# A change to a kernel

A Trainium2 kernel in raw Bass for eight cores. Each change is traced through the code before it is run; then its result is given, and at the end why.

## The inputs

From the reference program:

~~~python
D_MODEL = 1024
BATCH = 1
SEQ = 512
DEPTH = 1
N_META = 16
CHUNK = 64
PAD = CHUNK - N_META
M_HEADS = 4
R_HEADS = 4
HEAD_DIM = D_MODEL // (M_HEADS + R_HEADS)
M_WIDTH = M_HEADS * HEAD_DIM
R_WIDTH = R_HEADS * HEAD_DIM
MIX_WIDTH = M_WIDTH + R_WIDTH
PROJ_WIDTH = 4 * M_WIDTH + 4 * R_WIDTH + 2 * M_HEADS
PEER_HEADS = 8
PEER_KEYS = 128
PEER_EXPERTS = PEER_KEYS * PEER_KEYS
PEER_TOPK = 16
PEER_QDIM = 256
PEER_TOKEN_BLOCK = 256
ROPE_BASE = 10000.0
EPS = 1e-6
kernel_name = "hymba_mlstm_retnet_peer_block"
F32 = jnp.float32
_drawn_inputs = setup_inputs
def setup_inputs(seed: int = 0) -> dict:
    key = jax.random.key(seed)
    ks = jax.random.split(key, 16)
    nrm = jax.random.normal
    x = nrm(ks[0], (BATCH, SEQ, D_MODEL), F32)
    meta_tokens = nrm(ks[1], (N_META, D_MODEL), F32)
    norm1_w = 1.0 + 0.01 * nrm(ks[2], (DEPTH, D_MODEL), F32)
    w_in = nrm(ks[3], (DEPTH, D_MODEL, PROJ_WIDTH), F32) * D_MODEL ** -0.5
    i_bias = 0.1 * nrm(ks[4], (DEPTH, M_HEADS), F32)
    f_bias = jnp.linspace(3.0, 6.0, M_HEADS, dtype=F32)[None, :] + 0.01 * nrm(ks[5], (DEPTH, M_HEADS), F32)
    gate_bias = jnp.concatenate([i_bias, f_bias], axis=-1)
    m_norm_w = 1.0 + 0.01 * nrm(ks[6], (DEPTH, M_WIDTH), F32)
    r_norm_w = 1.0 + 0.01 * nrm(ks[7], (DEPTH, R_WIDTH), F32)
    w_out = nrm(ks[8], (DEPTH, MIX_WIDTH, D_MODEL), F32) * MIX_WIDTH ** -0.5
    norm2_w = 1.0 + 0.01 * nrm(ks[9], (DEPTH, D_MODEL), F32)
    peer_w_query = nrm(ks[10], (DEPTH, D_MODEL, PEER_HEADS * PEER_QDIM), F32) * D_MODEL ** -0.5
    peer_sub_keys = nrm(ks[11], (DEPTH, 2, PEER_KEYS, PEER_QDIM // 2), F32) * (PEER_QDIM // 2) ** -0.5
    peer_w_down = nrm(ks[12], (DEPTH, PEER_EXPERTS, D_MODEL), F32) * D_MODEL ** -0.5
    peer_w_up = nrm(ks[13], (DEPTH, PEER_EXPERTS, D_MODEL), F32) * PEER_HEADS ** -0.5
    final_norm_w = 1.0 + 0.01 * nrm(ks[14], (D_MODEL,), F32)
    return {"x": x, "meta_tokens": meta_tokens, "norm1_w": norm1_w, "w_in": w_in,
            "gate_bias": gate_bias, "m_norm_w": m_norm_w, "r_norm_w": r_norm_w, "w_out": w_out,
            "norm2_w": norm2_w, "peer_w_query": peer_w_query, "peer_sub_keys": peer_sub_keys,
            "peer_w_down": peer_w_down, "peer_w_up": peer_w_up, "final_norm_w": final_norm_w}
def setup_inputs(seed=0):
    import zlib
    import numpy as np
    out = dict(_drawn_inputs(seed))
    spreads = {}
    factors = {'m_norm_w': 23.843, 'r_norm_w': 41.726, 'norm2_w': 21.29, 'final_norm_w': 33.123}
    for name, (base, spread) in spreads.items():
        noise = np.random.default_rng([zlib.crc32(name.encode()), seed]).standard_normal(out[name].shape)
        drawn = base * np.exp(spread * noise) if base else spread * noise
        out[name] = __import__('jax').numpy.asarray(drawn.astype(out[name].dtype))
    for name, factor in factors.items():
        out[name] = (out[name] * factor).astype(out[name].dtype)
    return out
~~~

## The kernel

This version passes the check below. Parts that the changes do not touch are left out, as marked.

~~~python
import math
from contextlib import ExitStack
import concourse.bass as bass
from concourse import mybir
F32 = mybir.dt.float32
F32R = mybir.dt.float32r
F16 = mybir.dt.float16
BF16 = mybir.dt.bfloat16
U32 = mybir.dt.uint32
ALU = mybir.AluOpType
ACT = mybir.ActivationFunctionType
AX = mybir.AxisListType
CORES = 8
P = 128
D = 1024
KD = D // P
SEQ = 512
META = 16
PAD = 16
TOK = PAD + META + SEQ
NQ = SEQ // CORES
MH, RH = 4, 4
NH = MH + RH
HQ = MH * NQ
PH = 8
PAIRS = PH // 2
TOPK = 16
# ... lines 28 to 30 left out
SCALE = P ** -0.5
SMALL = 32
ROWS = [SMALL, P, P, P, P]
KT = len(ROWS)
T0 = [sum(ROWS[:t]) for t in range(KT)]
assert T0[-1] + ROWS[-1] == TOK
OWN = slice(TOK - NQ, TOK)
OWN0 = TOK - NQ - T0[-1]
# ... lines 39 to 46 stand in the diff
G_ROWS = 2 * F_ROW
G_FIRST = TOK // 2
RING = 8
B_Q = 0
B_KM = B_Q + KD + 1
B_KR_LAST = B_KM + MH
B_KR = [B_KM - 1] + list(range(B_KR_LAST, B_KR_LAST + RH - 1))
B_O = B_KR_LAST + RH - 1
B_V = B_O + KD
B_WO = B_V + NH
B_PQ = B_WO + NH
B_END = B_PQ + 4 * PAIRS
# ... lines 59 to 72 stand in the diff
def blocks_used(b):
    return b + 1 if b < B_KM else b if b < B_KR_LAST else b + 1 - RH
def ring_use(b):
# ... lines 76 to 81 left out
def mixer_peer_kernel(nc, x_keys, x_own_in, w_blocks, w_gates, gate_bias, head_gain_in, gain1_in, gain2_in, final_gain,
                      keys_in, consts_in, gate_consts, rope_in, ret_in, w_experts, out):
    ctx = ExitStack()
    with ctx:
        def sb(name, shape, dt=F32, scope=ctx):
            return scope.enter_context(nc.sbuf_tensor(name, shape, dt))
        def sem(name):
            return ctx.enter_context(nc.semaphore(name))
        def share_place(name, *groups):
            made, most = [], 0
            for group in groups:
                with ExitStack() as region:
                    made += [sb(n, shape, dt, region) for n, shape, dt in group]
                most = max(most, sum(math.prod(shape[1:]) * (2 if dt in (F16, BF16) else 4) for n, shape, dt in group))
            sb(name, [P, -(-most // 4)])
            return made
        raw = sb("raw", [P, RING, D])
        ident = sb("ident", [P, P])
        one_row = sb("one_row", [1, P])
        consts = sb("consts", [P, C_END])
# ... lines 102 to 105 left out
        xt_h, xt_l, wv = share_place("xt_place", [("xt_h", [P, KD, TOK], F32R), ("xt_l", [P, KD, TOK], F32R)],
# ... lines 107 to 110 left out
        with ExitStack() as mixer_rows:
            xn_h = sb("xn_h", [P, KT, D], F32R, mixer_rows)
            xn_l = sb("xn_l", [P, KT, D], F32R, mixer_rows)
            with ExitStack() as region:
                xf = sb("xf", [P, KT, D], scope=region)
                gain_row = sb("gain_row", [1, D], scope=region)
                junk = sb("junk", [P, D], scope=region)
                wg = sb("wg", [P, KD, G_ROWS], scope=region)
                wg_split = sb("wg_split", [P, KD, 2, G_ROWS], F32R, region)
            with ExitStack() as region:
                krot = sb("krot", [P, 2, TOK], scope=region)
# ... lines 122 to 128 stand in the diff
                pm_l = sb("pm_l", [P, KT, HQ], F32R, region)
        with ExitStack() as region:
            rows = sb("rows", [P, GRING, 2, D], scope=region)
# ... lines 132 to 137 left out
        qp_h, qp_l, paT, gmask, diag, junk2, query_rows, qx, sc = share_place(
# ... lines 139 to 149 left out
        eidx = sb("eidx", [P, PAIRS, TOPK], U32)
        dist = sb("dist", [P, PAIRS, TOPK])
        expd = sb("expd", [P, PAIRS, TOPK])
        den = sb("den", [P, PAIRS, 2])
# ... lines 154 to 174 stand in the diff
        hstat = sb("hstat", [P, 2, 4, 2])
        rden = sb("rden", [P, 2])
        ps = ctx.enter_context(nc.psum_tensor("ps", [P, 8, 512], F32))
        x_loaded = [sem(f"x_loaded{t}") for t in range(KT)]
        w_loaded = [sem(f"w_loaded{u}") for u in range(RING)]
        gathered = [sem(f"gathered{s}") for s in range(GRING)]
        first_loaded, wg_loaded, const_loaded, rope_loaded, table_loaded = (
            sem(n) for n in ("first_loaded", "wg_loaded", "const_loaded", "rope_loaded", "table_loaded"))
        res_loaded, stored = sem("res_loaded"), sem("stored")
        ident_ready, gain_spread = sem("ident_ready"), sem("gain_spread")
        pq_loaded = [sem(f"pq_loaded{i}") for i in range(PAIRS)]
        q_rows_ready, q_tr = sem("q_rows_ready"), sem("q_tr")
        wv_loaded = [sem(f"wv_loaded{g}") for g in range(2)]
# ... lines 188 to 199 stand in the diff
        y_done = sem("y_done")
        query_read, q_turned, doubled, hg_doubled = (sem(n) for n in ("query_read", "q_turned", "doubled", "hg_doubled"))
        best_routed, qx_ready, sc_done, sc_ready, sc_used = (sem(n) for n in ("best_routed", "qx_ready", "sc_done", "sc_ready", "sc_used"))
        dist_ready, exp_ready, routed, dotted, gated, diag_ready, added = (
            sem(n) for n in ("dist_ready", "exp_ready", "routed", "dotted", "gated", "diag_ready", "added"))
        h_squared, h_summed, y_squared, y_summed, f_r, f_dve = (
            sem(n) for n in ("h_squared", "h_summed", "y_squared", "y_summed", "f_r", "f_dve"))
        block = ctx.enter_context(nc.Block())
        def per_head(ap):
            return ap.rearrange("p (h q) -> p h q", q=NQ)
# ... lines 210 to 215 left out
        def tile_cols(t):
            return slice(T0[t], T0[t] + ROWS[t])
# ... lines 218 to 223 left out
        def pair(j):
            return slice(j * P, (j + 1) * P)
        def token_half(n):
            return xt2[:, 2 * n:2 * n + 2, :, :].rearrange("p j a q -> p (j a q)"), ps[:, 1 + 2 * n, 0:2 * P]
        def turned_query(i, half):
            at = (2 + i % 2) * P
            return ps[:, 2 + half, at:at + P]
# ... lines 231 to 236 stand in the diff
        def _(sp):
            def load_block(b):
                n = ring_use(b)
                if n >= RING:
                    before = RINGED[n - RING]
                    if before in B_KR:
                        sp.wait_ge(k_lo, B_KR.index(before) + 1)
# ... lines 244 to 264 left out
            sp.dma_start(consts[:, :], consts_in).then_inc(const_loaded, 16)
            sp.dma_start(gconst[:, :], gate_consts).then_inc(const_loaded, 16)
            for b in range(B_KM, B_KR_LAST):
                load_block(b)
# ... lines 269 to 275 stand in the diff
            for b in range(B_O + 1, B_V):
                load_block(b)
            sp.wait_ge(k_done, RH)
            for h in range(NH):
                sp.dma_start(wv[:, h, :], w_blocks[B_V + h, :, :]).then_inc(wv_loaded[h // MH], 16)
            sp.dma_start(h_res[:, :], x_own_in).then_inc(res_loaded, 16)
            sp.dma_start(gain2[:, :], gain2_in).then_inc(res_loaded, 16)
            sp.dma_start(fgain[:, :], final_gain).then_inc(res_loaded, 16)
            for b in range(B_WO, B_PQ):
                load_block(b)
# ... lines 286 to 293 stand in the diff
            sp.wait_ge(pa_done, 2 * (KD // 2))
            load_queries(1)
            sp.wait_ge(w_used, blocks_used(B_WO - 1))
            load_queries(3)
            sp.wait_ge(f_dve, 1)
            sp.dma_start(out[:, 0:512], hg[0:NQ, 0:512]).then_inc(stored, 16)
            sp.wait_ge(stored, 32)
        @block.gpsimd
        def _(pool):
            def split_low(h):
                pool.wait_ge(k_hi, h + 1)
                nc.gpsimd.tensor_tensor(wk_l[:, h % 2, :], raw[:, ring_use(B_KR[h]) % RING, :], wk_h[:, h % 2, :].bitcast(F32),
                                        ALU.subtract).then_inc(k_lo, 1)
            nc.gpsimd.memset(one_row[:, :], 1.0).then_inc(ident_ready, 1)
            nc.gpsimd.memset(ident[:, :], 1.0).then_inc(ident_ready, 1)
            for n, way in enumerate((1, -1)):
                pool.wait_ge(ident_ready, n + 2)
                nc.gpsimd.affine_select(out=ident[:, :], in_=ident[:, :], compare_op=ALU.is_ge, fill=0.0, base=0,
# ... lines 312 to 323 stand in the diff
                i, k = divmod(n, TOPK)
                if n == 0:
                    pool.wait_ge(best_routed, 1)
# ... lines 327 to 336 left out
        def _(act):
            own = [0]
            def link(ins):
                own[0] += 1
                ins.then_inc(act_step, 1)
                act.wait_ge(act_step, own[0])
# ... lines 343 to 356 left out
            def high_rows(n):
                t = NORM_OF[n]
                act.wait_ge(nt_xn, n + 1)
                if t == 0:
                    nc.scalar.copy(xn_h[SECOND_ROWS, t, :], xf[FIRST_ROWS, t, :])
                nc.scalar.copy(xn_h[0:ROWS[t], t, :], xf[0:ROWS[t], t, :]).then_inc(xn_hi, 1)
            def split_high(h):
                b = ring_use(B_KR[h])
                act.wait_ge(w_loaded[b % RING], 16 * (b // RING + 1))
                if h >= 2:
                    act.wait_ge(k_done, h - 1)
                nc.scalar.copy(wk_h[:, h % 2, :], raw[:, b % RING, :]).then_inc(k_hi, 1)
# ... lines 369 to 379 left out
            high_xt(2)
            token_rstd(4)
            high_xt(3)
            act.wait_ge(wg_loaded, 32)
            nc.scalar.copy(wg_split[:, :, 0, :], wg[:, :, :]).then_inc(wg_hi, 1)
            high_xt(4)
            act.wait_ge(w_used, KD)
            nc.scalar.copy(q_rows, ps[:, 4, :]).then_inc(q_rows_ready, 1)
            split_high(0)
# ... lines 389 to 415 stand in the diff
                nc.scalar.copy(*weighted_bank(g, b)).then_inc(pa_ready, 1)
            def head_rstd(g):
                act.wait_ge(mean_ready, g + 1)
                for j in range(2):
                    last = nc.scalar.activation(hsq[:, g, pair(j)], hx[:, g, pair(j)], ACT.Square, bias=hstat[:, g, 1, j:j + 1],
                                                accum_out=hstat[:, g, 2, j:j + 1])
                link(last)
                link(nc.scalar.activation(hstat[:, g, 2, :], hstat[:, g, 2, :], ACT.Ln, bias=EPS, scale=1.0 / P))
                nc.scalar.activation(hstat[:, g, 3, :], hstat[:, g, 2, :], ACT.Exp, scale=-0.5).then_inc(hr_ready, 1)
# ... lines 425 to 447 stand in the diff
                act.wait_ge(w_used, blocks_used(B_PQ + 4 * i + 3))
                nc.scalar.copy(query_rows[:, i % 2, :], ps[:, 4 + i % 2, 0:2 * P]).then_inc(query_read, 1)
                for half in range(2):
                    act.wait_ge(q_turned, 2 * i + half + 1)
                    nc.scalar.copy(qx[:, i % 2, half * P:(half + 1) * P], turned_query(i, half)).then_inc(qx_ready, 1)
# ... lines 453 to 501 left out
        def _(dve):
# ... lines 503 to 508 left out
            def link(ins):
                step(ins)
                behind()
# ... lines 512 to 533 left out
            low_xt(2)
            norm_rows(4)
            low_xt(3)
            dve.wait_ge(wg_hi, 1)
            nc.vector.tensor_tensor(wg_split[:, :, 1, :], wg[:, :, :], wg_split[:, :, 0, :].bitcast(F32), ALU.subtract).then_inc(wg_lo, 1)
            low_xt(4)
            gi, gf, gt, one = (g_rows[:, n, :] for n in range(4))
            live = gconst[:, 0:TOK]
            dve.wait_ge(g_mm, 1)
            dve.wait_ge(const_loaded, 32)
            g_parts = ((slice(0, G_FIRST), 6), (slice(G_FIRST, TOK), 7))
            for dst, bank in g_parts:
                for gate, row in ((gf, F_ROW), (gi, 0)):
                    part = slice(row, row + MH)
                    last = nc.vector.tensor_scalar(gate[:, dst], ps[part, bank, 0:dst.stop - dst.start], gb[part, :], None, ALU.add)
            link(last)
            for dst, bank in g_parts:
                for gate, row in ((gf, F_ROW), (gi, 0)):
                    part = slice(G_ROWS + row, G_ROWS + row + MH)
                    last = nc.vector.tensor_tensor(gate[:, dst], gate[:, dst], ps[part, bank, 0:dst.stop - dst.start], ALU.add)
            link(last)
            nc.vector.scalar_tensor_tensor(gt, gf, -1.0, gf, ALU.mult, ALU.min).then_inc(g_an, 1)
            link(nc.vector.memset(one, 1.0))
            dve.wait_ge(g_ln, 1)
            link(nc.vector.scalar_tensor_tensor(gf, gf, 0.0, gt, ALU.min, ALU.subtract))
            link(nc.vector.tensor_tensor(gf, gf, live, ALU.mult))
            link(nc.vector.tensor_tensor_scan(gt, one, gf, 0.0, ALU.mult, ALU.add))
# ... lines 561 to 567 stand in the diff
                dve.wait_ge(qp_hi, b + 1)
                nc.vector.tensor_tensor(two_tiles(qp_l, b), ps[:, QP_BANK + b, :], two_tiles(qp_h, b).bitcast(F32), ALU.subtract).then_inc(qp_lo, 1)
            def turn_keys(h):
# ... lines 571 to 579 stand in the diff
                link(nc.vector.tensor_tensor(halves(krot[:, slot, :]), src, halves(rope[:, 0, :]), ALU.mult))
# ... lines 581 to 600 stand in the diff
            for src, dst in ((high, low), (low, high)):
                nc.vector.tensor_tensor(per_head(tmp[dst, 0, :]), per_head(qT[src, 1, :]),
                                        rope[src, 1, OWN].unsqueeze(1).broadcast_to([P // 2, RH, NQ]), ALU.mult)
# ... lines 604 to 621 stand in the diff
                    values = ps[:, V_BANK[g], pair(j)]
                    scale, by = (rden[:, j:j + 1], og[:, 0, pair(j)]) if g == 0 else (1.0, consts[:, C_ONE:C_ONE + P])
                    last = nc.vector.scalar_tensor_tensor(hx[:, g, pair(j)], values, scale, by, ALU.mult, ALU.mult, accum_out=hstat[:, g, 0, j:j + 1])
                link(last)
                nc.vector.tensor_scalar(hstat[:, g, 1, :], hstat[:, g, 0, :], -1.0 / P, None, ALU.mult).then_inc(mean_ready, 1)
                dve.wait_ge(mean_ready, g + 1)
                for j in range(2):
                    scale = head_gain[:, 0, pair(j)] if g == 0 else og[:, 1, pair(j)]
                    last = nc.vector.scalar_tensor_tensor(tmp[:, g, pair(j)], hx[:, g, pair(j)], hstat[:, g, 1, j:j + 1], scale, ALU.add, ALU.mult)
                step(last)
            def head_outputs(g):
                dve.wait_ge(hr_ready, g + 1)
# ... lines 634 to 660 stand in the diff
            head_outputs(1)
            dve.wait_ge(res_loaded, 48)
            dve.wait_ge(w_used, blocks_used(B_PQ - 1))
            for half in range(2):
                cols = slice(half * 2 * P, (half + 1) * 2 * P)
                nc.vector.tensor_tensor(h_gained[:, cols], ps[:, 0, cols], gain2[:, cols], ALU.mult).then_inc(hg_ready, 1)
# ... lines 667 to 752 left out
        def _(pe):
            def three(out_ap, stat, mov, first=True, last=True):
                for i, (s_, m_) in enumerate(((stat[0], mov[0]), (stat[0], mov[1]), (stat[1], mov[0]))):
                    ins = nc.tensor.matmul(out_ap, s_, m_, start=first and i == 0, stop=last and i == 2)
                return ins
# ... lines 758 to 768 left out
            def own_columns_times(b0, bank, ks):
                for k in ks:
                    w = block_of(b0 + k)
                    for half in range(2):
                        ins = nc.tensor.matmul(column_tile(bank, half), xq[:, k, :], w[:, half * 512:(half + 1) * 512], start=k == 0, stop=k == KD - 1)
                    ins.then_inc(w_used, 1)
# ... lines 775 to 803 left out
            pe.wait_ge(wg_lo, 1)
            pe.wait_ge(nt_lo, KT)
            for bank, cols in ((6, slice(0, G_FIRST)), (7, slice(G_FIRST, TOK))):
                for k in range(KD):
                    for n, part in enumerate((xt_h, xt_l)):
# ... lines 809 to 825 stand in the diff
            ins.then_inc(q_tr, 1)
            retention_keys(0)
# ... lines 828 to 887 stand in the diff
                        pe.wait_ge(*before[k])
                    w = slice(k * P, (k + 1) * P)
                    at = (k % 2) * HQ
                    out_ap = ps[:, PX_BANKS[g][k // 2], at:at + HQ]
                    nc.tensor.matmul(out_ap, xn_h[STACK, 0, w], p_h[STACK, 0, :], start=True, stop=False)
                    for t in range(1, KT):
                        ins = three(out_ap, (xn_h[:, t, w], xn_l[:, t, w]), (p_h[:, t, :], p_l[:, t, :]), False, t == KT - 1)
                    if k % 2 == 1:
                        ins.then_inc(pa_done, 1)
# ... lines 897 to 907 left out
            def turn_heads(g):
                pe.wait_ge(yn_ready, g + 1)
                for j in range(2):
                    ins = nc.tensor.transpose(ps[:, Y_BANK, g * HQ + j * P:g * HQ + (j + 1) * P], tmp[:, g, pair(j)], ident[:, :])
                ins.then_inc(y_tr, 1)
            def residual(bank):
                for half in range(2):
# ... lines 915 to 930 stand in the diff
            turn_heads(0)
            pe.wait_ge(res_loaded, 48)
            residual(0)
# ... lines 934 to 976 left out
            for half in range(2):
                part = slice(half * NQ, (half + 1) * NQ)
# ... lines 979 to 987 left out
            for n in range(PAIRS * TOPK):
                last = n == PAIRS * TOPK - 1
# ... lines 990 to 995 left out
            nc.tensor.matmul(ps[:, 7, 0:1], consts[:, C_MASK:C_MASK + 2 * NQ], sums[:, KT + 2:KT + 3], start=True, stop=True).then_inc(y_summed, 1)
def shape_constants(np):
    f32 = np.float32
    consts = np.zeros((P, C_END), f32)
    half = P // 2
    consts[:, C_ONE:C_ONE + P] = 1.0
# ... lines 1002 to 1013 stand in the diff
        front = PAD + NQ * (CORES - 1 - c)
        g = np.zeros((MH, TOK + MH * P), f32)
        g[:, front:TOK] = 1.0
        for h in range(MH):
            g[h, TOK + h * P:TOK + (h + 1) * P] = 1.0
        gate_consts.append(g)
        pos = (np.arange(TOK) - front).astype(f32)
        ang = np.tile((pos[None, :] * inv[:, None]).astype(f32).astype(np.float64), (2, 1))
# ... lines 1022 to 1028 stand in the diff
    import concourse.bacc as bacc
    from concourse.bass_utils import run_bass_kernel_spmd
    def columns(w):
        w = np.asarray(w)
# ... lines 1033 to 1040 left out
    part = [w_in0[:, n * MH * P:(n + 1) * MH * P] for n in range(8)]
# ... lines 1042 to 1047 left out
    consts, ret, gate_consts, rope = shape_constants(np)
# ... lines 1049 to 1079 left out
~~~

## The check

Each version is built for the chip and then run in the instruction-level simulator with its race detector on. The run must end, and the outputs must be finite and agree with the reference within bounds. A version can fail by a data race, a semaphore race, a deadlock, NaN or inf, wrong values, a read of memory that it has not written, or a refusal by the build. The simulator fills memory that was never written with NaN and refuses most reads of bytes that still belong to an earlier tile. The race detector takes semaphore waits and drains, with what follows from them, as order. Queue order serves between TensorE's matmuls and transposes, except in the row-tile case below; on another engine it does not order a compute instruction's write after an earlier compute instruction's read, whatever the distance. It also counts as data races, when nothing orders them, two engines on one PSUM bank and 32-partition quadrant, reads included; two matmuls from different row tiles of one tiling mode into one bank and quadrant; and two Pool instructions in which different Q7 cores both read or both write the same 16 partitions, the cores being counted from each operand's start partition. A wait on an engine's compute instruction covers its earlier compute instructions. Most reads of SBUF or PSUM bytes last written under another tensor's name are refused, padding included.

## Change 1, to the kernel above

~~~diff
--- before.py
+++ after.py
@@ -39,8 +39,12 @@
 FIRST_ROWS, SECOND_ROWS, THIRD_ROWS = (slice(n * SMALL, (n + 1) * SMALL) for n in range(3))
 STACK = slice(0, 3 * SMALL)
 BIG = slice(1, KT)
-S_AT = [(7, 0), (4, 0), (4, HQ), (5, 0), (5, HQ)]
-S_ORDER = [1, 2, 3, 4, 0]
+S_BANK = [4, 6]
+U_BANK = [0, 2]
+OWN_AT = 288
+R_BANK = [4, 0]
+TURN_BANK = 6
+TURN_SMALL = 4
 KHALF = TOK // 2
 NORM_OF = [KT - 1] + list(range(KT - 1))
 F_ROW = 32
@@ -59,14 +63,15 @@
 C_ONE = 0
 C_MASK = P
 C_IOTA = C_MASK + 2 * NQ
-C_END = C_IOTA + TOPK
+C_PAST = C_IOTA + TOPK
+C_END = C_PAST + NQ
 GRING = 9
 DRING = 4
 QP_BANK = 4
-PX_BANKS = [[0, 1, 2, 3], [4, 5, 7, 3]]
-O_BANK = 6
+PX_BANKS = [[2, 3, 0, 1], [5, 7, 6, 4]]
+O_BANK = 5
 V_BANK = [2, 1]
-Y_BANK = 6
+Y_BANK = 3
 PQ_SLOT = [14, 10]
 def gather_at(i, k):
     return i * TOPK + k
@@ -122,7 +127,7 @@
                 pr_h = sb("pr_h", [P, KT, HQ], F32R, region)
                 pr_l = sb("pr_l", [P, KT, HQ], F32R, region)
                 kshift = sb("kshift", [P, 2, TOK], scope=region)
-                prob = sb("prob", [P, KT, HQ], scope=region)
+                prob = sb("prob", [P, 2, TOK], scope=region)
                 with ExitStack() as inner:
                     g_rows = sb("g_rows", [MH, 4, TOK], scope=inner)
                 pm_h = sb("pm_h", [P, KT, HQ], F32R, region)
@@ -154,21 +159,21 @@
         dots = sb("dots", [P, PAIRS, TOPK])
         acts = sb("acts", [P, PAIRS, TOPK])
         gates = sb("gates", [P, PAIRS, TOPK])
-        gconst, ret, sc_rest, cand, cand_rest, eq, pick = share_place(
-            "ret_place", [("gconst", [MH, TOK + MH * P], F32)], [("ret", [P, KT, HQ], F32)],
+        gconst, sc_rest, cand, cand_rest, eq, pick = share_place(
+            "gconst_place", [("gconst", [MH, TOK + MH * P], F32)],
             [("sc_rest", [P, 2, NKEY], F32), ("cand", [P, TOPK, TOPK], F32), ("cand_rest", [P, TOPK * TOPK], F32),
              ("eq", [P, 2, 2 * TOP8, TOPK], F16), ("pick", [P, 2, 2 * TOP8, TOPK], F16)])
         rope, xt2, y = share_place("rope_place", [("rope", [P, 2, TOK], F32)], [("xt2", [P, KD // 2, 2, NQ], F32), ("y", [P, NH, NQ], F32)])
         xq = sb("xq", [P, KD, NQ])
-        ones_r = sb("ones_r", [P, P], F32R)
+        ret = sb("ret", [P, 2, TOK])
         gb = sb("gb", [G_ROWS, 1])
         own_rows = sb("own_rows", [MH, 2, NQ])
-        u_col = sb("u_col", [P, KT, MH])
+        own_col = sb("own_col", [P, 4])
         qT = sb("qT", [P, 2, HQ])
         qrot = sb("qrot", [P, HQ])
         tmp = sb("tmp", [P, 2, HQ])
-        floor_bc = sb("floor_bc", [P, HQ])
-        hden = sb("hden", [P, HQ])
+        hsum = sb("hsum", [P, 2])
+        hden = sb("hden", [P, 2])
         og = sb("og", [P, 2, HQ])
         hx = sb("hx", [P, 2, HQ])
         hsq = sb("hsq", [P, 2, HQ])
@@ -188,12 +193,12 @@
         w_used, k_hi, k_lo, k_done, k_turned = (sem(n) for n in ("w_used", "k_hi", "k_lo", "k_done", "k_turned"))
         act_step, dve_step = sem("act_step"), sem("dve_step")
         nt_r, nt_xn, nt_tr, nt_hi, nt_lo, own_xn, own_tr, xq_act, xq_dve, xn_hi, xn_split = (sem(n) for n in ("nt_r", "nt_xn", "nt_tr", "nt_hi", "nt_lo", "own_xn", "own_tr", "xq_act", "xq_dve", "xn_hi", "xn_split"))
-        wg_hi, wg_lo, g_mm, g_an, g_ln, g_u, g_fl, bc_done = (sem(n) for n in ("wg_hi", "wg_lo", "g_mm", "g_an", "g_ln", "g_u", "g_fl", "bc_done"))
-        ones_ready, d_pre, d_exp, d_mask, floor_ready = (sem(n) for n in ("ones_ready", "d_pre", "d_exp", "d_mask", "floor_ready"))
+        wg_hi, wg_lo, g_mm, g_an, g_ln, g_u = (sem(n) for n in ("wg_hi", "wg_lo", "g_mm", "g_an", "g_ln", "g_u"))
+        u_done, d_exp, floor_ready, qr_done, qr_ready = (sem(n) for n in ("u_done", "d_exp", "floor_ready", "qr_done", "qr_ready"))
         q_ready, qp_done, qp_hi, qp_lo, rot_ready = (sem(n) for n in ("q_ready", "qp_done", "qp_hi", "qp_lo", "rot_ready"))
-        s_done, p_ready, p_hi, p_lo, sr_done, pr_ready, pr_hi, pr_lo = (sem(n) for n in ("s_done", "p_ready", "p_hi", "p_lo", "sr_done", "pr_ready", "pr_hi", "pr_lo"))
-        den_done, den_read, den_ready, den_turned, pa_done, pa_ready = (
-            sem(n) for n in ("den_done", "den_read", "den_ready", "den_turned", "pa_done", "pa_ready"))
+        s_done, p_ready, p_turned, p_hi, p_lo, sr_done, pr_ready, pr_turned, pr_hi, pr_lo = (
+            sem(n) for n in ("s_done", "p_ready", "p_turned", "p_hi", "p_lo", "sr_done", "pr_ready", "pr_turned", "pr_hi", "pr_lo"))
+        pa_done, pa_ready = sem("pa_done"), sem("pa_ready")
         o_ready, mean_ready, hr_ready, yn_ready, y_tr, y_ready = (
             sem(n) for n in ("o_ready", "mean_ready", "hr_ready", "yn_ready", "y_tr", "y_ready"))
         hg_ready, h_ready, n2_tr, xt2_first, xt2_second = (sem(n) for n in ("hg_ready", "h_ready", "n2_tr", "xt2_first", "xt2_second"))
@@ -231,6 +236,13 @@
         def column_tile(bank, half):
             return ps[half * NQ:(half + 1) * NQ, bank, :]
         q_rows = hx[:, :, :].rearrange("p g n -> p (g n)")
+        query_part = [ap[:, :, :].rearrange("p g n -> p (g n)") for ap in (hx, tmp, hsq, og)]
+        def halves(ap):
+            return ap.rearrange("p (c n) -> p c n", c=2)
+        def both(bank):
+            return ps[:, bank:bank + 2, 0:KHALF]
+        turned_big = ps[:, TURN_BANK:TURN_BANK + 2, :].rearrange("p b (t n) -> p (b t) n", n=HQ)
+        turned_small = ps[FIRST_ROWS, TURN_SMALL, 0:HQ]
         def two_tiles(ap, b):
             return ap[:, 2 * b:2 * b + 2, :].rearrange("p k n -> p (k n)")
         @block.sync
@@ -269,7 +281,6 @@
             sp.dma_start(rope[:, :, :], rope_in).then_inc(rope_loaded, 16)
             for b in range(B_KR_LAST, B_O + 1):
                 load_block(b)
-            sp.wait_ge(bc_done, 1)
             sp.dma_start(ret[:, :, :], ret_in).then_inc(table_loaded, 16)
             sp.dma_start(head_gain[:, :, :], head_gain_in).then_inc(table_loaded, 16)
             sp.dma_start(keys_t[:, :, :], keys_in).then_inc(table_loaded, 16)
@@ -286,8 +297,7 @@
             def load_queries(i):
                 for n in range(4):
                     sp.dma_start(query_place(i)[:, n, :], w_blocks[B_PQ + 4 * i + n, :, :]).then_inc(pq_loaded[i], 16)
-            sp.wait_ge(den_done, 1)
-            sp.wait_ge(pr_lo, 2)
+            sp.wait_ge(pa_done, KD // 2)
             load_queries(0)
             sp.wait_ge(w_used, blocks_used(B_V + MH - 1))
             load_queries(2)
@@ -312,12 +322,6 @@
                                         pattern=[[way, P]], channel_multiplier=-way).then_inc(ident_ready, 1)
             split_low(0)
             split_low(1)
-            pool.wait_ge(const_loaded, 32)
-            nc.gpsimd.tensor_copy(ones_r[:, :], consts[:, C_ONE:C_ONE + P]).then_inc(ones_ready, 1)
-            pool.wait_ge(d_exp, 2)
-            last = prob[:, KT - 1, :]
-            nc.gpsimd.affine_select(out=per_head(last), in_=per_head(last), compare_op=ALU.is_ge, fill=0.0, base=OWN0,
-                                    pattern=[[0, MH], [1, NQ]], channel_multiplier=-1).then_inc(d_mask, 1)
             split_low(2)
             split_low(3)
             for n in range(PAIRS * TOPK):
@@ -389,27 +393,33 @@
             high_rows(0)
             act.wait_ge(q_tr, 1)
             nc.scalar.copy(qT[:, :, :].rearrange("p g (h q) -> p h g q", q=NQ), ps[:, 5, :].rearrange("p (h g q) -> p h g q", g=2, q=NQ)).then_inc(q_ready, 1)
-            for n in range(1, KT):
-                high_rows(n)
+            split_high(1)
+            high_rows(1)
+            high_rows(2)
             act.wait_ge(g_an, 1)
             link(nc.scalar.activation(g_rows[:, 2, :], g_rows[:, 2, :], ACT.Exp))
             nc.scalar.activation(g_rows[:, 2, :], g_rows[:, 2, :], ACT.Ln, bias=1.0).then_inc(g_ln, 1)
-            split_high(1)
+            for b in range(4):
+                act.wait_ge(qr_done, b + 1)
+                nc.scalar.copy(query_part[b], ps[:, QP_BANK + b, :]).then_inc(qr_ready, 1)
+            high_rows(3)
+            high_rows(4)
             for b in range(4):
                 high_qp(b)
-            act.wait_ge(g_u, 1)
-            nc.scalar.activation(own_rows[:, 1, :], own_rows[:, 1, :], ACT.Exp, scale=-1.0).then_inc(g_fl, 1)
-            act.wait_ge(bc_done, 1)
-            nc.scalar.copy(floor_bc[:, :], ps[:, 6, HQ:2 * HQ]).then_inc(floor_ready, 1)
-            act.wait_ge(d_pre, 1)
-            nc.scalar.activation(prob[:, BIG, :], prob[:, BIG, :], ACT.Exp, scale=-1.0).then_inc(d_exp, 1)
-            nc.scalar.activation(prob[FIRST_ROWS, 0, :], prob[FIRST_ROWS, 0, :], ACT.Exp, scale=-1.0).then_inc(d_exp, 1)
-            def high_probs(dst, ready, done):
-                act.wait_ge(ready, 1)
-                nc.scalar.copy(dst[:, BIG, :], prob[:, BIG, :]).then_inc(done, 1)
-                act.wait_ge(ready, 2)
+            split_high(2)
+            def decay(j):
+                act.wait_ge(u_done, j + 1)
+                nc.scalar.activation(halves(prob[:, j, :]), both(U_BANK[j]), ACT.Exp, bias=own_col[:, j:j + 1]).then_inc(d_exp, 1)
+            act.wait_ge(u_done, 1)
+            link(nc.scalar.copy(own_col[:, 0:2], ps[:, 1, OWN_AT:OWN_AT + 2]))
+            decay(0)
+            nc.scalar.activation(own_col[:, 2:4], ps[:, 1, OWN_AT + 2:OWN_AT + 4], ACT.Exp, scale=-1.0).then_inc(floor_ready, 1)
+            decay(1)
+            def high_probs(dst, turned, done):
+                act.wait_ge(turned, 1)
+                nc.scalar.copy(dst[:, BIG, :], turned_big).then_inc(done, 1)
                 for part in (THIRD_ROWS, FIRST_ROWS):
-                    ins = nc.scalar.copy(dst[part, 0, :], prob[FIRST_ROWS, 0, :])
+                    ins = nc.scalar.copy(dst[part, 0, :], turned_small)
                 ins.then_inc(done, 1)
             def read_weighted(g, b):
                 act.wait_ge(pa_done, 4 * g + b + 1)
@@ -425,23 +435,22 @@
             def read_heads(g):
                 act.wait_ge(y_tr, g + 1)
                 nc.scalar.copy(y[:, g * MH:(g + 1) * MH, :].rearrange("p h q -> p (h q)"), ps[:, Y_BANK, g * HQ:(g + 1) * HQ]).then_inc(y_ready, 1)
-            split_high(2)
-            high_probs(pm_h, p_ready, p_hi)
             split_high(3)
+            high_probs(pm_h, p_turned, p_hi)
             act.wait_ge(w_used, blocks_used(B_V - 1))
             nc.scalar.activation(og[:, :, :].rearrange("p g n -> p (g n)"), ps[:, O_BANK, :], ACT.Exp, scale=-1.0)
             nc.scalar.copy(tmp[:, 1, :], ps[:, O_BANK, HQ:2 * HQ]).then_inc(o_ready, 1)
-            high_probs(pr_h, pr_ready, pr_hi)
-            for b in range(KD // 2):
-                read_weighted(0, b)
-            act.wait_ge(den_done, 1)
-            nc.scalar.activation(hden[:, :], ps[:, 0, 0:HQ], ACT.Abs).then_inc(den_read, 1)
+            read_weighted(0, 0)
+            read_weighted(0, 1)
+            high_probs(pr_h, pr_turned, pr_hi)
+            read_weighted(0, 2)
+            read_weighted(0, 3)
             read_weighted(1, 0)
             head_rstd(0)
             read_weighted(1, 1)
-            read_heads(0)
             read_weighted(1, 2)
             read_weighted(1, 3)
+            read_heads(0)
             head_rstd(1)
             read_heads(1)
             def read_query(i):
@@ -561,7 +570,7 @@
             link(nc.vector.tensor_tensor(gi, gi, gt, ALU.subtract))
             link(nc.vector.tensor_tensor(gi, gi, live, ALU.mult))
             link(nc.vector.tensor_tensor_scan(gf, one, gi, 0.0, ALU.mult, ALU.max))
-            nc.vector.tensor_copy(own_rows[:, 0, :], gf[:, OWN])
+            nc.vector.tensor_scalar(own_rows[:, 0, :], gf[:, OWN], -1.0, None, ALU.mult)
             nc.vector.tensor_tensor(own_rows[:, 1, :], gf[:, OWN], gt[:, OWN], ALU.add).then_inc(g_u, 1)
             low, high = slice(0, P // 2), slice(P // 2, P)
             def low_qp(b):
@@ -571,9 +580,7 @@
                 slot = h % 2
                 dve.wait_ge(k_done, h + 1)
                 if h >= 2:
-                    dve.wait_ge(sr_done, h - 1)
-                def halves(ap):
-                    return ap.rearrange("p (c n) -> p c n", c=2)
+                    dve.wait_ge(sr_done, 1)
                 src = ps[:, 2 * slot:2 * slot + 2, 0:KHALF]
                 for a, b in ((high, low), (low, high)):
                     nc.vector.tensor_tensor(halves(kshift[b, slot, :]), src[a], halves(rope[a, 1, :]), ALU.mult)
@@ -581,20 +588,11 @@
                 nc.vector.tensor_tensor(krot[:, slot, :], krot[:, slot, :], kshift[:, slot, :], ALU.add).then_inc(k_turned, 1)
             for b in range(4):
                 low_qp(b)
-            for n, t in enumerate(NORM_OF):
-                r = ROWS[t]
+            def low_tokens(n):
+                t = NORM_OF[n]
                 dve.wait_ge(xn_hi, n + 1)
                 low_rows = xn_h[THIRD_ROWS, t, :] if t == 0 else xn_l[:, t, :]
-                nc.vector.tensor_tensor(low_rows, xf[0:r, t, :], xn_h[0:r, t, :].bitcast(F32), ALU.subtract).then_inc(xn_split, 1)
-            dve.wait_ge(floor_ready, 1)
-            nc.vector.tensor_copy(u_col[FIRST_ROWS, 0, :], ps[FIRST_ROWS, 7, HQ:HQ + MH])
-            link(nc.vector.tensor_copy(u_col[:, BIG, :].rearrange("p t h -> p (t h)"), ps[:, 7, HQ + MH:HQ + KT * MH]))
-            dve.wait_ge(xn_split, KT)
-            for t in range(KT):
-                r = ROWS[t]
-                last = nc.vector.tensor_tensor(per_head(prob[0:r, t, :]), per_head(ps[0:r, 6, 0:HQ]),
-                                               u_col[0:r, t, :].unsqueeze(2).broadcast_to([r, MH, NQ]), ALU.subtract)
-            last.then_inc(d_pre, 1)
+                nc.vector.tensor_tensor(low_rows, xf[0:ROWS[t], t, :], xn_h[0:ROWS[t], t, :].bitcast(F32), ALU.subtract).then_inc(xn_split, 1)
             dve.wait_ge(rope_loaded, 16)
             turn_keys(0)
             dve.wait_ge(q_ready, 1)
@@ -604,18 +602,21 @@
             link(nc.vector.tensor_tensor(per_head(qrot[:, :]), per_head(qT[:, 1, :]), rope[:, 0, OWN].unsqueeze(1).broadcast_to([P, RH, NQ]), ALU.mult))
             nc.vector.tensor_tensor(qrot[:, :], qrot[:, :], tmp[:, 0, :], ALU.add).then_inc(rot_ready, 1)
             turn_keys(1)
-            def weigh_scores(weights, ready):
-                for t in S_ORDER:
-                    bank, at = S_AT[t]
-                    r = ROWS[t]
-                    ins = nc.vector.scalar_tensor_tensor(prob[0:r, t, :], ps[0:r, bank, at:at + HQ], SCALE, weights[0:r, t, :], ALU.mult, ALU.mult)
-                    if t in (KT - 1, 0):
-                        ins.then_inc(ready, 1)
+            past = consts[:, C_PAST:C_PAST + NQ]
+            def weigh_memory(j):
+                dve.wait_ge(d_exp, j + 1)
+                link(nc.vector.tensor_tensor(prob[:, j, OWN], prob[:, j, OWN], past, ALU.mult))
+                dve.wait_ge(s_done, j + 1)
+                nc.vector.scalar_tensor_tensor(halves(prob[:, j, :]), both(S_BANK[j]), SCALE, halves(prob[:, j, :]), ALU.mult, ALU.mult,
+                                               accum_out=hsum[:, j:j + 1]).then_inc(p_ready, 1)
+            def weigh_retention(j):
+                dve.wait_ge(sr_done, j + 1)
+                nc.vector.scalar_tensor_tensor(halves(ret[:, j, :]), both(R_BANK[j]), SCALE, halves(ret[:, j, :]), ALU.mult, ALU.mult).then_inc(pr_ready, 1)
             def low_probs(dst_h, dst_l, done_h, done_l):
                 dve.wait_ge(done_h, 1)
-                nc.vector.tensor_tensor(dst_l[:, BIG, :], prob[:, BIG, :], dst_h[:, BIG, :].bitcast(F32), ALU.subtract).then_inc(done_l, 1)
+                nc.vector.tensor_tensor(dst_l[:, BIG, :], turned_big, dst_h[:, BIG, :].bitcast(F32), ALU.subtract).then_inc(done_l, 1)
                 dve.wait_ge(done_h, 2)
-                nc.vector.tensor_tensor(dst_h[SECOND_ROWS, 0, :], prob[FIRST_ROWS, 0, :], dst_h[FIRST_ROWS, 0, :].bitcast(F32), ALU.subtract).then_inc(done_l, 1)
+                nc.vector.tensor_tensor(dst_h[SECOND_ROWS, 0, :], turned_small, dst_h[FIRST_ROWS, 0, :].bitcast(F32), ALU.subtract).then_inc(done_l, 1)
             def head_sums(g):
                 dve.wait_ge(w_used, blocks_used(B_V + MH * (g + 1) - 1))
                 for j in range(2):
@@ -634,27 +635,30 @@
                 behind()
                 nc.vector.tensor_tensor(by_pair(tmp[:, g, :]), by_pair(tmp[:, g, :]), hstat[:, g, 3, :].unsqueeze(2).broadcast_to([P, 2, P]),
                                         ALU.mult).then_inc(yn_ready, 1)
-            dve.wait_ge(s_done, KT)
-            dve.wait_ge(d_exp, 2)
-            dve.wait_ge(d_mask, 1)
-            weigh_scores(prob, p_ready)
+            weigh_memory(0)
+            low_tokens(0)
+            low_tokens(1)
+            weigh_memory(1)
+            low_tokens(2)
+            low_tokens(3)
+            dve.wait_ge(table_loaded, 48)
+            weigh_retention(0)
+            low_tokens(4)
+            turn_keys(2)
+            dve.wait_ge(floor_ready, 1)
+            dve.wait_ge(p_ready, 2)
+            link(nc.vector.scalar_tensor_tensor(hden[:, :], hsum[:, :], -1.0, hsum[:, :], ALU.mult, ALU.max))
+            link(nc.vector.tensor_tensor(hden[:, :], hden[:, :], own_col[:, 2:4], ALU.max))
+            link(nc.vector.reciprocal(rden[:, :], hden[:, :]))
             low_probs(pm_h, pm_l, p_hi, p_lo)
-            for h in range(2, RH):
-                turn_keys(h)
-            dve.wait_ge(table_loaded, 48)
-            dve.wait_ge(sr_done, RH)
-            dve.wait_ge(p_lo, 2)
-            weigh_scores(ret, pr_ready)
-            low_probs(pr_h, pr_l, pr_hi, pr_lo)
+            turn_keys(3)
+            weigh_retention(1)
             dve.wait_ge(o_ready, 1)
             link(nc.vector.tensor_scalar(og[:, :, :], og[:, :, :], 1.0, None, ALU.add))
             link(nc.vector.reciprocal(og[:, :, :], og[:, :, :]))
             link(nc.vector.tensor_tensor(og[:, 1, :], og[:, 1, :], tmp[:, 1, :], ALU.mult))
             link(nc.vector.tensor_tensor(og[:, 1, :], og[:, 1, :], head_gain[:, 1, :], ALU.mult))
-            dve.wait_ge(den_read, 1)
-            nc.vector.tensor_tensor(hden[:, :], hden[:, :], floor_bc[:, :], ALU.max).then_inc(den_ready, 1)
-            dve.wait_ge(den_turned, 1)
-            link(nc.vector.reciprocal(rden[:, :], ps[:, 0, HQ:HQ + 2]))
+            low_probs(pr_h, pr_l, pr_hi, pr_lo)
             head_sums(0)
             head_outputs(0)
             head_sums(1)
@@ -809,17 +813,19 @@
                         ins = nc.tensor.matmul(ps[0:2 * G_ROWS, bank, 0:cols.stop - cols.start], wg_split[:, k, :, :].rearrange("p a g -> p (a g)"),
                                                part[:, k, cols], start=k == n == 0, stop=k == KD - 1 and n == 1)
             ins.then_inc(g_mm, 1)
-            def retention_keys(h):
+            def retention_keys(h, cs=range(2)):
                 pe.wait_ge(k_lo, h + 1)
                 if h >= 2:
                     pe.wait_ge(k_turned, h - 1)
-                for c in range(2):
+                    pe.wait_ge(d_exp, h - 1)
+                for c in cs:
                     cols = slice(c * KHALF, (c + 1) * KHALF)
                     for k in range(KD):
                         w = slice(k * P, (k + 1) * P)
                         ins = three(ps[:, 2 * (h % 2) + c, 0:KHALF], (wk_h[:, h % 2, w], wk_l[:, h % 2, w]), (xt_h[:, k, cols], xt_l[:, k, cols]),
                                     k == 0, k == KD - 1)
-                ins.then_inc(k_done, 1)
+                if cs[-1] == 1:
+                    ins.then_inc(k_done, 1)
             pe.wait_ge(q_rows_ready, 1)
             for h in range(MH):
                 ins = nc.tensor.transpose(ps[:, 5, h * P:(h + 1) * P], q_rows[:, h * P:(h + 1) * P], ident[:, :])
@@ -828,60 +834,77 @@
             turned = [block_of(B_KM + h) for h in range(MH)]
             pe.wait_ge(q_ready, 1)
             pe.wait_ge(g_an, 1)
+            for j in range(2):
+                for half in range(2):
+                    for odd in range(2):
+                        h = 2 * j + odd
+                        ins = nc.tensor.matmul(column_tile(QP_BANK + 2 * j + half, odd), qT[:, 0, h * NQ:(h + 1) * NQ], turned[h][:, half * 512:(half + 1) * 512],
+                                               start=True, stop=True)
+                    ins.then_inc(qr_done, 1)
+            retention_keys(1, range(0, 1))
+            pe.wait_ge(qr_done, 4)
+            pe.sem_inc(w_used, MH)
+            pe.wait_ge(qr_ready, 4)
             for k in range(KD):
-                for h in range(MH):
-                    at = (k % 2) * HQ + h * NQ
-                    ins = nc.tensor.matmul(ps[:, QP_BANK + k // 2, at:at + NQ], turned[h][:, k * P:(k + 1) * P], qT[:, 0, h * NQ:(h + 1) * NQ],
-                                           start=True, stop=True)
+                for j in range(2):
+                    at = (k % 2) * HQ + j * P
+                    part, in_part = query_part[2 * j + k // 4], slice(k % 4 * P, (k % 4 + 1) * P)
+                    ins = nc.tensor.transpose(ps[:, QP_BANK + k // 2, at:at + P], part[:, in_part], ident[:, :])
                 if k % 2 == 1:
                     ins.then_inc(qp_done, 1)
-            pe.wait_ge(qp_done, KD // 2)
-            pe.sem_inc(w_used, MH)
-            retention_keys(1)
-            pe.wait_ge(g_u, 1)
+            retention_keys(1, range(1, 2))
+            def memory_scores(j):
+                for c in range(2):
+                    cols = slice(c * KHALF, (c + 1) * KHALF)
+                    for k in range(KD):
+                        ins = three(ps[:, S_BANK[j] + c, 0:KHALF], (qp_h[:, k, pair(j)], qp_l[:, k, pair(j)]), (xt_h[:, k, cols], xt_l[:, k, cols]),
+                                    k == 0, k == KD - 1)
+                ins.then_inc(s_done, 1)
+            def spread_gates(j):
+                pe.wait_ge(k_turned, j + 1)
+                if j == 0:
+                    pe.wait_ge(g_u, 1)
+                    for odd in range(2):
+                        part = slice(odd * NQ, (odd + 1) * NQ)
+                        for n in range(2):
+                            at = OWN_AT + 2 * n
+                            nc.tensor.matmul(ps[part, 1, at:at + 2], own_rows[:, n, :], ident[0:MH, odd:MH:2], start=True, stop=True)
+                at = TOK + 2 * j * P + NQ
+                for c in range(2):
+                    ins = nc.tensor.matmul(ps[:, U_BANK[j] + c, 0:KHALF], gconst[:, at:at + P], g_rows[:, 0, c * KHALF:(c + 1) * KHALF], start=True, stop=True)
+                ins.then_inc(u_done, 1)
+            def retention_scores(j):
+                if j == 0:
+                    pe.wait_ge(rot_ready, 1)
+                    pe.wait_ge(p_ready, 1)
+                else:
+                    pe.wait_ge(k_turned, RH)
+                for c in range(2):
+                    for odd in range(2):
+                        h = 2 * j + odd
+                        ins = nc.tensor.matmul(ps[odd * NQ:(odd + 1) * NQ, R_BANK[j] + c, 0:KHALF], qrot[:, h * NQ:(h + 1) * NQ],
+                                               krot[:, odd, c * KHALF:(c + 1) * KHALF], start=True, stop=True)
+                ins.then_inc(sr_done, 1)
+            def turn_probs(rows_of, turned_done):
+                for t in range(KT):
+                    for j in range(2):
+                        out_ap = turned_small[:, pair(j)] if t == 0 else turned_big[:, t - 1, pair(j)]
+                        ins = nc.tensor.transpose(out_ap, rows_of[:, j, tile_cols(t)], ident[:, :])
+                ins.then_inc(turned_done, 1)
             pe.wait_ge(const_loaded, 32)
             pe.wait_ge(qp_lo, 4)
-            for t in range(KT):
-                nc.tensor.transpose(ps[0:ROWS[t], 7, HQ + t * MH:HQ + (t + 1) * MH], g_rows[:, 0, tile_cols(t)], ident[0:MH, 0:MH])
-            pe.wait_ge(g_fl, 1)
-            for n in range(2):
-                for h in range(MH):
-                    at = n * HQ + h * NQ
-                    ins = nc.tensor.matmul(ps[:, 6, at:at + NQ], gconst[:, TOK + h * P:TOK + (h + 1) * P], own_rows[:, n, :], start=True, stop=True)
-            ins.then_inc(bc_done, 1)
-            for t in S_ORDER:
-                if t == 0:
-                    pe.wait_ge(d_pre, 1)
-                bank, at = S_AT[t]
-                cols = tile_cols(t)
-                for k in range(KD):
-                    ins = three(ps[0:ROWS[t], bank, at:at + HQ], (xt_h[:, k, cols], xt_l[:, k, cols]), (qp_h[:, k, :], qp_l[:, k, :]),
-                                k == 0, k == KD - 1)
-                ins.then_inc(s_done, 1)
-            def retention_scores(h):
-                pe.wait_ge(k_turned, h + 1)
-                if h == 0:
-                    pe.wait_ge(rot_ready, 1)
-                    pe.wait_ge(p_ready, 2)
-                for t in range(KT):
-                    bank, at = S_AT[t]
-                    ins = nc.tensor.matmul(ps[0:ROWS[t], bank, at + h * NQ:at + (h + 1) * NQ], krot[:, h % 2, tile_cols(t)],
-                                           qrot[:, h * NQ:(h + 1) * NQ], start=True, stop=True)
-                ins.then_inc(sr_done, 1)
+            memory_scores(0)
+            spread_gates(0)
+            memory_scores(1)
+            spread_gates(1)
+            retention_scores(0)
             retention_keys(2)
-            retention_scores(0)
+            retention_keys(3)
+            pe.wait_ge(p_ready, 2)
+            pe.wait_ge(pr_ready, 1)
+            turn_probs(prob, p_turned)
+            own_columns_times(B_O, O_BANK, range(KD))
             retention_scores(1)
-            retention_keys(3)
-            retention_scores(2)
-            own_columns_times(B_O, O_BANK, range(KD))
-            retention_scores(3)
-            def denominators():
-                high_low = slice(0, SECOND_ROWS.stop)
-                nc.tensor.matmul(ps[:, 0, 0:HQ], ones_r[high_low, :], pm_h[high_low, 0, :], start=True, stop=False)
-                for t in range(1, KT):
-                    for n, part in enumerate((pm_h, pm_l)):
-                        ins = nc.tensor.matmul(ps[:, 0, 0:HQ], ones_r[:, :], part[:, t, :], start=False, stop=t == KT - 1 and n == 1)
-                ins.then_inc(den_done, 1)
             def weighted_tokens(g, p_h, p_l, ks, before={}):
                 for k in ks:
                     if k in before:
@@ -915,16 +938,12 @@
                     nc.tensor.matmul(column_tile(bank, half), ident[:, half * NQ:(half + 1) * NQ], h_res[:, :], start=True, stop=False)
             pe.wait_ge(xn_split, KT)
             pe.wait_ge(p_lo, 2)
-            weighted_tokens(0, pm_h, pm_l, range(KD))
-            pe.wait_ge(ones_ready, 1)
-            pe.wait_ge(pa_ready, 1)
-            denominators()
+            weighted_tokens(0, pm_h, pm_l, range(KD // 2))
+            pe.wait_ge(pr_ready, 2)
+            turn_probs(ret, pr_turned)
+            weighted_tokens(0, pm_h, pm_l, range(KD // 2, KD))
             pe.wait_ge(pr_lo, 2)
             weighted_tokens(1, pr_h, pr_l, range(2))
-            pe.wait_ge(den_ready, 1)
-            for j in range(2):
-                ins = nc.tensor.matmul(ps[:, 0, HQ + j:HQ + j + 1], hden[0:1, pair(j)], consts[0:1, C_ONE:C_ONE + 1], start=True, stop=True)
-            ins.then_inc(den_turned, 1)
             pe.wait_ge(o_ready, 1)
             head_values(0)
             weighted_tokens(1, pr_h, pr_l, range(2, KD))
@@ -1002,12 +1021,12 @@
     for p in range(P):
         consts[p, C_MASK + p % NQ] = consts[p, C_MASK + NQ + p % NQ] = 1.0
     consts[:, C_IOTA:C_IOTA + TOPK] = np.arange(TOPK)
-    ret = np.zeros((P, KT, RH, NQ), f32)
-    for t in range(KT):
-        gap = np.arange(TOK - NQ, TOK)[None, :] - (T0[t] + np.arange(ROWS[t]))[:, None]
-        for h in range(RH):
-            lg = math.log1p(-2.0 ** (-5.0 - h))
-            ret[:ROWS[t], t, h] = np.where(gap >= 0, np.exp(lg * np.maximum(gap, 0)), 0.0)
+    consts[:, C_PAST:C_PAST + NQ] = np.arange(NQ)[None, :] <= np.arange(P)[:, None] % NQ
+    ret = np.zeros((2, NQ, RH // 2, TOK), f32)
+    gap = np.arange(TOK - NQ, TOK)[:, None] - np.arange(TOK)[None, :]
+    for h in range(RH):
+        lg = math.log1p(-2.0 ** (-5.0 - h))
+        ret[h % 2, :, h // 2] = np.where(gap >= 0, np.exp(lg * np.maximum(gap, 0)), 0.0)
     gate_consts, rope = [], []
     inv = (f32(10000.0) ** (-np.arange(half, dtype=f32) / f32(half))).astype(f32)
     for c in range(CORES):
@@ -1022,7 +1041,7 @@
         sin = np.sin(ang)
         sin[half:] *= -1.0
         rope.append(np.stack([np.cos(ang), sin], axis=1).astype(f32))
-    return consts, ret.reshape(P, KT, HQ), gate_consts, rope
+    return consts, ret.reshape(P, RH // 2, TOK), gate_consts, rope
 def kernel(x, meta_tokens, norm1_w, w_in, gate_bias, m_norm_w, r_norm_w, w_out, norm2_w,
            peer_w_query, peer_sub_keys, peer_w_down, peer_w_up, final_norm_w):
     import numpy as np
~~~

### Trace

1. Hunks in order.
 - Constants: `S_BANK`, `U_BANK`, `R_BANK`, `OWN_AT`, `TURN_BANK` and `TURN_SMALL` replace `S_AT`; `C_PAST` is added; `PX_BANKS`, `O_BANK` and `Y_BANK` change.
 - Memory: `prob` and `ret` become `[P, 2, TOK]`, and `ret` gets its own place. `own_col` and `hsum` are new; `ones_r`, `u_col` and `floor_bc` go.
 - Semaphores: `u_done`, `qr_done`, `qr_ready`, `p_turned` and `pr_turned` come in; the `den_*`, `d_pre`, `d_mask` and `bc_done` family goes.
 - Views: `query_part`, `halves`, `both`, `turned_big`, `turned_small`.
 - SP: the `bc_done` wait dropped, two others replaced by one for `pa_done`. Pool: the ones copy and the mask removed.
 - ACT: query rows, `decay` and `high_probs` now read PSUM; order changed.
 - DVE: `low_tokens` moved after `turn_keys`; `weigh_memory`, `weigh_retention` and denominators rewritten.
 - PE: query rows then transposes, scores by query row, `spread_gates`, `turn_probs`.
 - Host: the `C_PAST` mask and the new layout of `ret`.

2. Gate columns. `at = TOK + 2 * j * P + NQ` takes 128 columns of `gconst`: for j=0, 64 from head 0 and 64 from head 1; for j=1, heads 2 and 3. Each `own_rows` matmul with `ident[0:MH, odd:MH:2]` gives `[64, 2]`, with column j for head 2j+odd. The exponent is u minus the running max, from `own_rows[:, 0]` negated. The floor is exp(-m). The values agree.

3. Bank extents. KHALF = 272, so bank 1 holds 0:272 for `U_BANK[0] + 1` and 288:292 for the own columns. They are disjoint, and each group is a single `start=True` matmul, so the clearing of bits harms nothing. `turned_big` is banks 6 and 7 as four 256-column tiles (t = 1..4), and `turned_small` is bank 4. All fit.

4. Does the new PE order overwrite unread banks? `turn_probs(prob)` waits for `p_ready` 2 (banks 6, 7) and `pr_ready` 1 (banks 4, 5). `O_BANK` 5 is free through the same wait. `retention_scores(1)` into banks 0 and 1 waits for `k_turned` 4. `weighted_tokens(1, ..., range(2))` writes bank 5 before its `o_ready` wait, but `pr_lo` 2 follows `pr_hi`, which ACT issues after the `og` and `tmp` reads of bank 5. That one closes.

5. Does `retention_keys(2)` wait for every reader of bank 1? For h=2 it waits for `k_lo` 3, `k_turned` 1 and `d_exp` 1. ACT runs `decay(0)`, which raises `d_exp` to 1, and only then the activation that reads `ps[:, 1, OWN_AT + 2:OWN_AT + 4]` and raises `floor_ready`. `k_lo` 3 follows `split_high(2)`, earlier on ACT. `p_ready` 1 comes from `weigh_memory(0)`, which of ACT's semaphores waits for `d_exp` 1 only. `k_turned` 2 and `rot_ready` come from DVE work before that. So the c=1 writes to bank 1 are not ordered after the floor read. The Trainium skill's PSUM page makes any pair of engines on one bank and quadrant a collision, even at disjoint columns. This is a data race, reached one key half into `retention_keys(2)`.

6. Deadlock. DVE `turn_keys(2)` needs `k_done` 3 and `sr_done` 1; `retention_scores(0)` needs `p_ready` 1 and comes before `retention_keys(2)`. `retention_keys(3)` needs `k_lo` 4, from `split_high(3)`, placed before `high_probs(pm_h, ...)`. DVE then reaches `low_probs`, whose `p_hi` needs `p_turned`, which needs `p_ready` 2 and `pr_ready` 1, both already issued. `weigh_retention(1)` follows `turn_keys(3)`. No cycle appears in the printed lines.

7. Placement of `xf`. After `xn_l`, one region holds `xf` (5 × 1024 × 4 = 20480 bytes), `gain_row`, `junk`, `wg` and `wg_split`, and is closed. A second region starts at the same base: `krot` 0 to 4352, `pr_h` to 9472, `pr_l` to 14592, `kshift` to 18944, then `prob` to 23296. The printed lines 120 to 128 are all accounted for, so nothing lies between. Tile t of `xf` occupies 4096t to 4096t+4096.

8. Who reads `xf` last? Before the change all five low splits ran before `turn_keys(0)`, and `dve.wait_ge(xn_split, KT)` stood before the first `prob` write. Both guards are gone. The new DVE order is `low_qp` ×4, `turn_keys(0)`, the rotated queries, `turn_keys(1)`, `weigh_memory(0)`, then `low_tokens(0)`.

9. First trip. `turn_keys(0)` writes `krot[:, 0, :]` (0 to 2176) and `kshift[:, 0, :]` (14592 to 16768). `turn_keys(1)` writes `krot` 2176 to 4352 and `kshift` 16768 to 18944. `decay(0)` writes `prob[:, 0, :]`, 18944 to 21120. `low_tokens(0)` has t = NORM_OF[0] = 4 and reads `xf[0:128, 4, :]`, bytes 16384 to 20480. Every one of them is now `kshift` or `prob` data, on all 128 partitions.

10. Other trips. `low_tokens(1)` reads tile 0, bytes 0 to 4096, covered by `krot`. `low_tokens(2)` reads tile 1 from 4096, of which 256 bytes are `krot`. `low_tokens(3)` reads tile 2, 8192 to 12288, not yet overwritten. `low_tokens(4)` reads tile 3, 12288 to 16384, whose end is `kshift`. Could a wait rescue trip 0? Its only wait is `xn_hi` 1, about ACT's high copy.

11. Do the high copies also read overwritten bytes? ACT's `high_rows(4)` precedes `high_qp`; DVE's `low_qp` waits on `qp_hi` before `turn_keys(0)`. Those reads come first, so only the low reads break.

12. Legality and the host side. `scalar_tensor_tensor` takes one PSUM input; `both` covers two banks of one operand, as the old `src` did. `query_part` reuses `hx`, `tmp`, `hsq` and `og` as fp32; DVE's later write of `tmp` follows `qp_hi`, hence the transposes. `C_PAST` gives q' ≤ q per 64 partitions, the causal mask.

13. Weighing. Two faults stand. The `xf` read in `low_tokens(0)` follows the overwriting writes on every schedule and comes directly after `weigh_memory(0)`. The bank 1 race needs PE to be well inside `retention_keys(2)`, later. The forecast is a refused read of bytes that now belong to `kshift` and `prob`.

Verdict before the run: it reads memory that it has not written, or goes out of bounds (chance of passing: 4 in 100).

### Result

The version failed with a data race.

~~~text
RaceCondition: Single-core race (core 0)
READ(xf) without proper synchronization with prior op WRITE(prob) which is DVE instruction #49, but this READ is only synchronized with DVE instructions through #48.
Prior Instruction I-1059 : DVE TensorScalarPtr wait:S[s_done]>=1 out=[dt.float32@prob_set:[[1088, 128], [1, 544]], dt.float32@hsum_set:[[2, 128], [1, 1]]] in=[dt.float32@ps_set+2048:[[4096, 128], [512, 2], [1, 272]], 0.08838834764831845, dt.float32@prob_set:[[1088, 128], [1, 544]]] op0=AluOpType.mult reverse0=False op1=AluOpType.mult reverse1=False apply_transpose=False is_tensor_scalar_addr=False is_scalar_tensor_tensor=True is_tensor_tensor_scan=False negate_second_output=False  update:S[p_ready]++1
Current Instruction I-1061 : DVE TensorTensor wait:S[xn_hi]>=1 out=[dt.float32r@xn_l_set+4096:[[5120, 128], [1, 1024]]] in=[dt.float32@xf_set+4096:[[5120, 128], [1, 1024]], dt.float32@xn_h_set+4096:[[5120, 128], [1, 1024]]] op=AluOpType.subtract  update:S[xn_split]++1
~~~

## Trying a fix

Step 9 found it: DVE #49, I-1059, writes `prob` over the last `xf` tile that I-1061 reads. The reads must precede `turn_keys(0)`, with `xn_split` waited on; moving `prob` alone leaves `krot` and `kshift`. Step 5's bank 1 floor read moves before `decay(0)`.

~~~diff
--- before.py
+++ after.py
@@ -413,6 +413,6 @@
             act.wait_ge(u_done, 1)
             link(nc.scalar.copy(own_col[:, 0:2], ps[:, 1, OWN_AT:OWN_AT + 2]))
+            nc.scalar.activation(own_col[:, 2:4], ps[:, 1, OWN_AT + 2:OWN_AT + 4], ACT.Exp, scale=-1.0).then_inc(floor_ready, 1)
             decay(0)
-            nc.scalar.activation(own_col[:, 2:4], ps[:, 1, OWN_AT + 2:OWN_AT + 4], ACT.Exp, scale=-1.0).then_inc(floor_ready, 1)
             decay(1)
             def high_probs(dst, turned, done):
@@ -594,4 +594,7 @@
                 low_rows = xn_h[THIRD_ROWS, t, :] if t == 0 else xn_l[:, t, :]
                 nc.vector.tensor_tensor(low_rows, xf[0:ROWS[t], t, :], xn_h[0:ROWS[t], t, :].bitcast(F32), ALU.subtract).then_inc(xn_split, 1)
+            for n in range(KT):
+                low_tokens(n)
+            dve.wait_ge(xn_split, KT)
             dve.wait_ge(rope_loaded, 16)
             turn_keys(0)
@@ -637,12 +640,7 @@
                                         ALU.mult).then_inc(yn_ready, 1)
             weigh_memory(0)
-            low_tokens(0)
-            low_tokens(1)
             weigh_memory(1)
-            low_tokens(2)
-            low_tokens(3)
             dve.wait_ge(table_loaded, 48)
             weigh_retention(0)
-            low_tokens(4)
             turn_keys(2)
             dve.wait_ge(floor_ready, 1)
~~~

All five `xf` reads finish before DVE writes `krot` or `kshift`, and `k_turned` followed by `u_done` carries that order to ACT's `prob` write. `d_exp` 1 now covers both own-column reads of bank 1. `xn_hi` 5 is already due before `high_qp`, so no waiting cycle arises. The remaining risk is a bank or place handover in left-out lines, since `PX_BANKS`, `O_BANK` and `Y_BANK` all changed; the printed handovers close, so passing is more likely than not. Chance of passing: 74 in 100.

The patched version passed the check.

The run confirms that the patched version passes; it was not run on a chip. The patch cures the fault: every low split reads live `xf` bytes, and DVE waits before overwriting them. It gives up interleaving the low splits with the score work. The bank 1 swap was not tested alone; by the printed waits, a PE wait for `floor_ready` in `retention_keys(2)` would also serve for bank 1. For the `xf` fault, places outside `xf` for `krot`, `kshift` and `prob` would serve if SBUF has the room. Neither was run.

## Why change 1 failed

A wait or a drain must order a later read after a write of the same bytes, on DVE too: the check takes semaphore waits and drains as order there, and among compute instructions queue order serves only between TensorE's matmuls and transposes, except in the row-tile case. Before the change, all five low splits came before `turn_keys(0)`, and `dve.wait_ge(xn_split, KT)` stood before the first `prob` write.

Ordering the moved reads after those writes would not help, since the check refuses bytes last written under another tensor's name.

Bank 1 has its own rule, from the check and the Trainium skill's page "PSUM — Partial Sum Buffer": two engines on one bank and quadrant need a wait between them, even at disjoint columns.

A chip would be harmed, by the code alone: tile 4's `xf` no longer exists when read, whatever the timing, and `xn_l` feeds `weighted_tokens`.

The trace in hindsight. Step 13 went wrong: "The forecast is a refused read of bytes that now belong to `kshift` and `prob`." Steps 7 to 9 had the right bytes and the right instruction. What was not tested is whether that read was ordered after the write directly in front of it. `weigh_memory(0)` ends in `.then_inc(p_ready, 1)`, and DVE waits for `p_ready` only later, at `dve.wait_ge(p_ready, 2)`; `low_tokens(0)` waits for `xn_hi` alone. So a race was open at the same instruction as the stale read, and the check reported the race.

Step 5's bank 1 race was never reported, since the check stopped earlier. It is real by the printed waits and the PSUM page, and the patched version removes it by issuing the `floor_ready` activation before `decay(0)`.

Step 11 holds: the high copies precede the overwriting on the printed waits.

To carry over. When a reader of a buffer is moved behind writers of another name on the same bytes, check first whether a wait orders it after the nearest such write. On DVE a missing one can be reported as a race before the stale contents are. Adding that wait is no cure: either the read comes before the writes and the writes wait for it, or the two buffers lie on different bytes.
